# A change to a kernel

A Trainium2 kernel in raw Bass. Each change is traced through the code before it is run; then its result is given, and at the end why.

## The inputs

From the reference program:

~~~python
D_MODEL = 1024
BATCH = 1
SEQ = 512
DEPTH = 1
GRID_W = 64
CTX_LEN = 256
HEAD_DIM = 64
A_Q_HEADS = D_MODEL // (2 * HEAD_DIM)
A_KV_HEADS = A_Q_HEADS // 4
B_Q_HEADS = D_MODEL // (2 * HEAD_DIM)
B_KV_HEADS = B_Q_HEADS // 4
A_Q_DIM = A_Q_HEADS * HEAD_DIM
A_KV_DIM = A_KV_HEADS * HEAD_DIM
B_Q_DIM = B_Q_HEADS * HEAD_DIM
B_KV_DIM = B_KV_HEADS * HEAD_DIM
PROJ_SIZES = (A_Q_DIM, A_KV_DIM, A_KV_DIM, B_Q_DIM, B_KV_DIM, B_KV_DIM)
IN_DIM = A_Q_DIM + 2 * A_KV_DIM + B_Q_DIM + 2 * B_KV_DIM
MIX_DIM = A_Q_DIM + B_Q_DIM
WINDOW = 128
BLOCK = 128
ROPE_THETA = 10000.0
N_GROUPS = 4
EXPERTS_PER_GROUP = 8
N_EXPERTS = N_GROUPS * EXPERTS_PER_GROUP
TOP_K_IN_GROUP = 2
EXPERT_FF = D_MODEL // 2
EPS = 1e-6
NEG_INF = -1e30
kernel_name = 'hymba_style_dual_attention_hier_moe_dit'
_drawn_inputs = setup_inputs
def setup_inputs(seed: int = 0) -> dict:
    key = jax.random.key(seed)
    ks = jax.random.split(key, 24)
    L, D = DEPTH, D_MODEL
    def normal(k, shape, scale):
        return jax.random.normal(k, shape, dtype=jnp.float32) * scale
    def gain(k, shape):
        return 1.0 + normal(k, shape, 0.02)
    return {
        'x': normal(ks[0], (BATCH, SEQ, D), 1.0),
        'c': normal(ks[1], (BATCH, D), 1.0),
        'ctx': normal(ks[2], (BATCH, CTX_LEN, D), 1.0),
        'c_ctx': normal(ks[3], (D,), 1.0),
        'w_mod': normal(ks[4], (L, D, 6 * D), 0.5 * D ** -0.5),
        'b_mod': normal(ks[5], (L, 6 * D), 0.02),
        'attn_pre_norm': gain(ks[6], (L, D)),
        'attn_post_norm': gain(ks[7], (L, D)),
        'w_in': normal(ks[8], (L, D, IN_DIM), D ** -0.5),
        'a_sink': normal(ks[9], (L, A_Q_HEADS), 0.5),
        'b_q_norm': gain(ks[10], (L, HEAD_DIM)),
        'b_k_norm': gain(ks[11], (L, HEAD_DIM)),
        'a_out_norm': gain(ks[12], (L, A_Q_DIM)),
        'b_out_norm': gain(ks[13], (L, B_Q_DIM)),
        'w_out': normal(ks[14], (L, MIX_DIM, D), MIX_DIM ** -0.5),
        'ffn_pre_norm': gain(ks[15], (L, D)),
        'ffn_post_norm': gain(ks[16], (L, D)),
        'w_group': normal(ks[17], (L, D, N_GROUPS), D ** -0.5),
        'b_group': normal(ks[18], (L, N_GROUPS), 0.01),
        'w_router': normal(ks[19], (L, D, N_EXPERTS), D ** -0.5),
        'b_router': normal(ks[20], (L, N_EXPERTS), 0.01),
        'w_gate': normal(ks[21], (L, N_EXPERTS, D, EXPERT_FF), D ** -0.5),
        'w_up': normal(ks[22], (L, N_EXPERTS, D, EXPERT_FF), D ** -0.5),
        'w_down': normal(ks[23], (L, N_EXPERTS, EXPERT_FF, D), EXPERT_FF ** -0.5),
    }
def setup_inputs(seed=0):
    import zlib
    import numpy as np
    out = dict(_drawn_inputs(seed))
    spreads = {}
    factors = {'attn_pre_norm': 3.969,
     'attn_post_norm': 3.997,
     'a_sink': 8.0,
     'b_q_norm': 8.0,
     'b_k_norm': 8.0,
     'a_out_norm': 3.803,
     'b_out_norm': 4.438,
     'ffn_post_norm': 8.0,
     'b_router': 4.312}
    for name, (base, spread) in spreads.items():
        noise = np.random.default_rng([zlib.crc32(name.encode()), seed]).standard_normal(out[name].shape)
        drawn = base * np.exp(spread * noise) if base else spread * noise
        out[name] = jnp.asarray(drawn.astype(out[name].dtype))
    for name, factor in factors.items():
        out[name] = (out[name] * factor).astype(out[name].dtype)
    return out
~~~

## The kernel

This version passes the check below. Parts that the changes do not touch are left out, as marked.

~~~python
import numpy as np
import concourse.bass as bass
from concourse import mybir
from contextlib import ExitStack
F32 = mybir.dt.float32
F32R = mybir.dt.float32r
BF16 = mybir.dt.bfloat16
I32 = mybir.dt.int32
ALU = mybir.AluOpType
ACT = mybir.ActivationFunctionType
AX = mybir.AxisListType
P = 128
D = 1024
SEQ, CTX = 512, 256
NT, NC = SEQ // P, CTX // P
KEYS = SEQ + CTX
NKB = KEYS // P
KD = D // P
IN_DIM = 1536
HD = 64
# ... lines 21 to 28 left out
CHUNK = 512
NMOD = 6 * D // CHUNK
# ... lines 31 to 33 left out
SCALE = HD ** -0.5
# ... lines 35 to 38 left out
for _name, _width in (("ident", P), ("cos", NT * HD), ("sin", NT * HD), ("selb", P), ("sel2", 2),
# ... lines 40 to 44 left out
def shape_constants():
# ... lines 46 to 50 left out
    axis = HD // 2
    inv = (THETA ** (-np.arange(0, axis, 2, dtype=np.float32) / axis)).astype(np.float32)
    tok = np.arange(SEQ)
    ang = np.concatenate([(tok // GRID_W).astype(np.float32)[:, None] * inv,
                          (tok % GRID_W).astype(np.float32)[:, None] * inv], axis=1)
    cos = np.repeat(np.cos(ang), 2, axis=1).reshape(NT, P, HD)
    sin = np.repeat(np.sin(ang), 2, axis=1).reshape(NT, P, HD)
# ... lines 58 to 60 left out
    put("selb", np.repeat((np.arange(P) % 32 == 0)[:, None], P, axis=1))
    put("sel2", np.stack([np.arange(P) % 32 == 0, np.arange(P) % 32 == 1], axis=1))
# ... lines 63 to 69 left out
def backbone_layer(nc, x, c, ctx_tok, c_ctx, w_mod, b_mod, attn_pre, attn_post, w_in, a_sink, bq_norm, bk_norm,
                   a_out, b_out, w_out, ffn_pre, ffn_post, w_group, b_group, w_router, b_router,
                   w_gate, w_up, w_down, cst_dram, out):
    KB = 1024
# ... lines 74 to 76 left out
    def at(name, shape, dt, off):
        return nc.alloc_sbuf_tensor_at(name, shape, dt, offset=BASE + off)
# ... lines 79 to 85 left out
    mslot = [at(f"mslot{j}", [P, KD, CHUNK], F32, 16 * KB * j) for j in range(4)]
    Q = at("Q", [P, HEADS, SEQ], F32R, 32 * KB)
    junk_in = at("junk_in", [P, D], F32, 144 * KB)
    V = at("V", [P, NKB, KVH * HD], F32, 64 * KB)
    pn = at("pn", [P, IN_DIM], F32, 70 * KB)
    QS = at("QS", [P, HEADS, 2 * HD], F32R, 76 * KB)
    rope_tmp = at("rope_tmp", [P, 2, 10, HD], F32, 76 * KB)
    KS = at("KS", [P, KVH, 2, 2 * HD], F32R, 84 * KB)
    gains = at("gains", [P, 10, HD], F32, 88 * KB)
# ... lines 95 to 100 stand in the diff
    junk = at("junk", [P, D], F32, 72 * KB)
    grp_junk = at("grp_junk", [P, 512], F32, 166 * KB)
    end_junk = at("end_junk", [P, D], F32, 120 * KB)
    mixg = at("mixg", [P, D], F32, 16 * KB)
    mixA = at("mixA", [P, D], F32, 76 * KB)
    oT = [at(f"oT{g}", [P, KD // 2, SEQ], F32, o * KB) for g, o in enumerate((24, 40))]
    win = at("win", [P, KD, IN_DIM], F32, 96 * KB)
    wout = at("wout", [P, KD, D], F32, 96 * KB)
    onat = at("onat", [P, NT, D], F32, 128 * KB)
    h2T = at("h2T", [P, KD, SEQ], F32, 128 * KB)
    hT = at("hT", [P, KD, KEYS], F32, 144 * KB)
# ... lines 112 to 119 left out
    xT = at("xT", [P, KD, P], F32, 112 * KB)
# ... lines 121 to 170 left out
    wr = keep("wr", [P, KD, NG + NE], F32)
# ... lines 172 to 175 left out
    modcol = keep("modcol", [P, 4, 2, KD], F32)
# ... lines 177 to 180 left out
    bss = keep("bss", [P, 10], F32)
# ... lines 182 to 194 left out
    with ctx:
        PS = ctx.enter_context(nc.psum_tensor("PS", [P, 8, CHUNK], F32))
        def sem(name):
            return ctx.enter_context(nc.semaphore(name))
        (x_in, stage_in, cst_in, small_in, rowgain_in, w_out_in, x_again, outs) = map(sem, (
            "x_in", "stage_in", "cst_in", "small_in", "rowgain_in", "w_out_in", "x_again", "outs"))
        wmod_in = [sem(f"wmod_in{j}") for j in range(4)]
        w_in_in = [sem(f"w_in_in{n}") for n in range(3)]
        slot_full = [sem(f"slot_full{j}_{h}") for j in range(6) for h in range(2)]
        slot_used = [sem(f"slot_used{j}_{h}") for j in range(6) for h in range(2)]
        (act_own, dve_own, pool_own, bf_ready, spad_zero, cols_done, spad_ready, ncol_ready, in_sq, in_rstd, xn_ready,
         mod_done, modrow_ready, modx_done, modx_taken, xt_done, hTx_ready, hTc_ready, qkv_done,
         pn_ready, bsq_ready, brstd_ready, roped, high_ready, heads_ready, stk_t) = map(sem, (
            "act_own", "dve_own", "pool_own", "bf_ready", "spad_zero", "cols_done", "spad_ready", "ncol_ready",
            "in_sq", "in_rstd", "xn_ready", "mod_done", "modrow_ready", "modx_done", "modx_taken",
            "xt_done", "hTx_ready", "hTc_ready", "qkv_done", "pn_ready", "bsq_ready", "brstd_ready",
            "roped", "high_ready", "heads_ready", "stk_t"))
        stk_evac = [sem("stk_evac_act"), sem("stk_evac_dve")]
# ... lines 213 to 228 left out
        end_ready = [sem("end_first_ready"), sem("end_second_ready")]
        final_added, y_half, bmod_in, sum_ready, ta_ready, ctx_in, xtx_out, xtc_out = map(sem, (
            "final_added", "y_half", "bmod_in", "sum_ready", "ta_ready", "ctx_in", "xtx_out", "xtc_out"))
        last_split, last_scat, row_done, row_taken, mixg_ready, x1_ready = map(sem, (
            "last_split", "last_scat", "row_done", "row_taken", "mixg_ready", "x1_ready"))
        block = ctx.enter_context(nc.Block())
# ... lines 235 to 241 stand in the diff
            for g in GROUPS[ti]:
                STK[ti, g] = len(STK)
        def stk_count(upto, parity):
            return (upto + 1 - parity) // 2
        UNITS = [(pr, qt, hh) for pr in range(8) for qt in range(NT) for hh in range(2)]
        def window(pr, qt):
            return (max(0, qt - 1), min(NT - 1, qt + 1)) if pr < 4 else (0, NT - 1)
        def score_span(pr, qt):
            lo, hi = window(pr, qt)
            n = (hi - lo + 1) * P
# ... lines 252 to 254 left out
        def heads_evac(ti, parity, eng, copy):
            for g in GROUPS[ti]:
                n = STK[ti, g]
                if n % 2 != parity:
                    continue
                eng.wait_ge(stk_t, n + 1)
                src = PS[:, 3 * (TURN.index(ti) % 2) + g % 3, :]
                cols = slice(ti * P, (ti + 1) * P)
                if g < 4:
                    copy(Q[:, 4 * g:4 * g + 4, cols], src.rearrange("p (h t) -> p h t", h=4)).then_inc(stk_evac[parity], 1)
                else:
                    v = 2 * (g - 4)
                    copy(K[:, v:v + 2, :, cols],
                         src.rearrange("p (v o t) -> p v o t", v=2, o=2)).then_inc(stk_evac[parity], 1)
# ... lines 269 to 274 left out
        def _(sp):
# ... lines 276 to 290 left out
            for n in range(3):
                sp.dma_start(win[:, :, n * 512:(n + 1) * 512],
                             w_in[0][:, n * 512:(n + 1) * 512].rearrange("(k p) n -> p k n", p=P)
                             ).then_inc(w_in_in[n], 16)
            for i in range(4, NMOD):
# ... lines 296 to 312 left out
            sp.wait_ge(qkv_done, 3 * NT + 2 * NC)
# ... lines 314 to 344 left out
        def _(pe):
            mm, tr = nc.tensor.matmul, nc.tensor.transpose
# ... lines 347 to 349 left out
            def mod_chunk(i):
                pe.wait_ge(wmod_in[mod_slot(i)], 16 if i < 4 else 16 * ((i - 4) // 2 + 2))
                if i:
                    pe.wait_ge(modrow_ready, i)
                for kk in range(2):
                    for g in range(4):
                        mm(PS[32 * g:32 * g + 32, 6, :], spad[:, 2 * g + kk, :], mslot[mod_slot(i)][:, 2 * g + kk, :],
                           start=(kk == 0), stop=(kk == 1 and g > 0))
                mm(PS[0:32, 6, :], ident[0:NMOD, i:i + 1].to_broadcast([NMOD, 32]), bmod[:, :],
                   start=False, stop=True).then_inc(mod_done, 1)
            def mod_spread(i):
                pe.wait_ge(modrow_ready, i + 1)
                if i:
                    pe.wait_ge(modx_taken, i)
                else:
                    pe.wait_ge(ncol_ready, 1)
                if i // 2 in (2, 5):
                    last = mm(PS[:, 7, :], k_("selb"), modrow[:, :], start=True, stop=True)
                else:
                    for b in range(4):
                        last = mm(PS[:, 7, 2 * b:2 * b + 2], modrow[:, b * P:(b + 1) * P], k_("sel2"),
                                  start=True, stop=True)
                last.then_inc(modx_done, 1)
# ... lines 373 to 384 left out
            for i in (0, 1):
                mod_chunk(i)
                mod_spread(i)
            pe.wait_ge(xn_ready, NT + NC)
            x_transposes(range(0, KD // 2))
            mod_chunk(2)
            x_transposes(range(KD // 2, KD))
            mod_spread(2)
            mod_chunk(3)
# ... lines 394 to 428 stand in the diff
                        pe.wait_ge(stk_evac[(n - 3) % 2], (n - 3) // 2 + 1)
                    for q in range(4):
# ... lines 431 to 436 stand in the diff
                    last = mm(PS[:, 5, 0:NG + NE], modcol[:, 2, 0, k:k + 1].to_broadcast([P, P]), wr[:, k, :],
                              start=(k == 0), stop=(k == KD - 1))
# ... lines 439 to 453 stand in the diff
            pe.wait_ge(stk_evac[1], stk_count(len(STK), 1))
            pe.wait_ge(modx_taken, NMOD)
            pe.wait_ge(bf_ready, 1)
            def scores(u):
                pr, qt, hh = UNITS[u]
                if u >= 2:
                    pe.wait_ge(p_ready, u - 1)
                kv, h = kv_head(pr), 2 * pr + hh
                lo, hi = window(pr, qt)
# ... lines 463 to 466 left out
                if end <= CHUNK:
                    o = S[:, 0:end].rearrange("p (a n) -> p a n", a=2)
                    a = lo * P // CTX
                    keys = lambda part: K[:, kv, part, :].rearrange("p (c n) -> p c n", n=CTX)[:, a::2 - a, :]
                else:
                    o = S[:, off:CHUNK]
                    keys = lambda part: K[:, kv, part, lo * P:(hi + 1) * P]
                mm(o, q, keys(0), start=True, stop=False)
                last = mm(o, q, keys(1), start=False, stop=not masks)
                for m, jb in masks:
                    at_ = off + (jb - lo) * P
                    last = mm(S[:, at_:at_ + P], identb[:, :], maskw[:, m, :], start=False, stop=(m, jb) == masks[-1])
                if end > CHUNK:
                    mm(S[:, CHUNK:end], q, K[:, kv, 0, SEQ:], start=True, stop=False)
                    last = mm(S[:, CHUNK:end], q, K[:, kv, 1, SEQ:], start=False, stop=True)
                last.then_inc(sc_done, 1)
            def prob_transposes(u):
                pr, qt, hh = UNITS[u]
                lo, hi = window(pr, qt)
                pe.wait_ge(p_ready, u + 1)
                if u:
                    pe.wait_ge(ptl_ready, u)
                    pe.wait_ge(ptc_ready, u)
                off, end = score_span(pr, qt)
                for n in range(hi - lo + 1):
                    tr(PS[:, 4, n * P:(n + 1) * P], Pb[:, u % 4, off + n * P:off + (n + 1) * P], ident)
                for n in range(2):
                    last = tr(PS[:, 5, n * P:(n + 1) * P], Pb[:, u % 4, end - CTX + n * P:end - CTX + (n + 1) * P], ident)
                last.then_inc(pt_done, 1)
            def values(pr, n):
# ... lines 497 to 504 left out
                for hh in range(2):
                    last = mm(PS[64 * hh:64 * hh + 64, 6, q0:q1], V[:, kb, kv * HD:(kv + 1) * HD],
# ... lines 507 to 518 left out
                for qt in range(NT):
                    last = tr(PS[:, 7, qt * P:(qt + 1) * P], onat[:, qt, pr * P:(pr + 1) * P], ident)
                last.then_inc(ont_done, 1)
            scores(0)
            scores(1)
            for u, (pr, qt, hh) in enumerate(UNITS):
                if pr >= 4:
# ... lines 526 to 535 stand in the diff
                    o_transposes(pr - 1)
            for n in range(NKB):
                values(7, n)
            o_again(6)
            def out_project(ti, g, halves=(0, 1)):
                for n in halves:
                    if ti and n == 0:
# ... lines 543 to 545 left out
                    for k in range(KD // 2):
                        last = mm(PS[:, 4 + 2 * g + n, :], oT[g][:, k, ti * P:(ti + 1) * P],
                                  wout[:, 4 * g + k, n * 512:(n + 1) * 512], start=(k == 0), stop=(k == KD // 2 - 1))
                    if n:
                        last.then_inc(proj_done[g], 1)
            def h2_transposes(ti):
# ... lines 552 to 555 left out
                for k in range(KD):
                    last = tr(PS[:, k // 4, (k % 4) * P:(k % 4 + 1) * P], x1[:, ti, k * P:(k + 1) * P], ident)
                last.then_inc(h2t_done, 1)
            def logits(ti):
# ... lines 560 to 562 left out
                for k in range(KD):
                    last = mm(PS[:, 2, ti * w:(ti + 1) * w], h2T[:, k, ti * P:(ti + 1) * P], wr[:, k, :],
                              start=(k == 0), stop=(k == KD - 1))
# ... lines 566 to 585 left out
            for ti in range(NT):
                for tj in range(ti + 1):
                    mm(PS[:, 3, ti * NE:(ti + 1) * NE], beforeb[:, :] if tj == ti else onesb[:, :],
                       maskb[:, tj, :], start=(tj == 0), stop=(tj == ti))
            for tj in range(NT):
                last = mm(PS[:, 3, NT * NE:(NT + 1) * NE], onesb[:, :], maskb[:, tj, :], start=(tj == 0), stop=(tj == NT - 1))
            last.then_inc(pos_done, 1)
            SCAT_BANKS = (6, 7, 5)
            def gather(n, ks=range(KD)):
                if 0 in ks:
                    pe.wait_ge(M_ready, n + 1)
                for k in ks:
                    for part in range(3):
                        for ti in range(NT):
                            last = mm(PS[:, k // 4, (k % 4) * P:(k % 4 + 1) * P],
# ... lines 601 to 605 left out
            def scatter(s, bank, done):
# ... lines 607 to 609 left out
                mm(o, lhs, yH[:, half], start=True, stop=False)
                mm(o, lhs, yL[:, half], start=False, stop=True).then_inc(done, 1)
            def product(m, it, between=None):
                for k in range(KD):
# ... lines 614 to 618 left out
                    for e in range(2):
                        last = mm(PS[CAP * e:CAP * (e + 1), 3 + m, :], xT[:, k, CAP * e:CAP * (e + 1)],
                                  slot[j][:, e, k % 4, :], start=(k == 0), stop=(k == KD - 1))
# ... lines 622 to 625 left out
            def expert_pair(it, more=True):
# ... lines 627 to 651 left out
                if more:
                    gather(it + 1, range(6, KD))
                pe.wait_ge(hidT_ready, it + 1)
                for f in range(KF):
                    pe.wait_ge(slot_full[8 + f], 16 * it + 16)
                    for n in range(2):
                        for e in range(2):
                            last = mm(PS[CAP * e:CAP * (e + 1), 6 + n, :], hidT[:, f, CAP * e:CAP * (e + 1)],
# ... lines 660 to 680 left out
        def _(act):
# ... lines 682 to 692 left out
            act.dma_start(gains[:, 0, :], spread(bq_norm[0], [P, HD])).then_inc(small_in, 16)
            act.dma_start(gains[:, 8, :], spread(bk_norm[0], [P, HD])).then_inc(small_in, 16)
# ... lines 695 to 700 left out
            def mod_row(i):
                act.wait_ge(mod_done, i + 1)
                if i:
                    act.wait_ge(modx_done, i)
                fn(modrow[:, :], PS[:, 6, :], ACT.Copy).then_inc(modrow_ready, 1)
            mod_row(0)
# ... lines 707 to 716 left out
            def ctx_out(ks):
                for k in ks:
                    act.wait_ge(xt_done, k + 1)
                    fn(hT[:, k, SEQ:], PS[:, 2 * (k % 3) + 1, 0:CTX], ACT.Copy).then_inc(xtc_out, 1)
            mod_row(1)
            ctx_out(range(0, KD // 2))
            mod_row(2)
            ctx_out(range(KD // 2, KD))
            mod_row(3)
            act.wait_ge(modx_taken, 4)
            act.wait_ge(xtc_out, KD)
            for k in range(KD):
                fn(hT[:, k, SEQ:], hT[:, k, SEQ:], ACT.Identity,
                   bias=modcol[:, 0, 1, k:k + 1], scale=modcol[:, 1, 1, k:k + 1]).then_inc(hTc_ready, 1)
            def heads_out(t):
                ti = TURN[t]
                if t:
                    act.wait_ge(heads_ready, 2 * t)
# ... lines 735 to 740 stand in the diff
                    else:
                        fn(pn[:, 512 + 768 * n:768 + 768 * n], PS[:, b + n, 0:256], ACT.Copy).then_inc(pn_ready, 1)
                    if t in MODS and n < 2:
                        mod_row(MODS[t] + n)
# ... lines 745 to 755 stand in the diff
                       pg[:, :, 0:512].rearrange("p g (h d) -> p g h d", d=HD), ACT.Copy)
                for g in range(2):
# ... lines 758 to 763 stand in the diff
            heads_evac(TURN[LAST_TURN], 0, act, act_copy)
            def context_probs(u):
                pr, qt, hh = UNITS[u]
                act.wait_ge(pt_done, u + 1)
                if pr >= 2:
                    act.wait_ge(av_done, pr - 1)
                fn(PT[pr % 2][:, hh, 4:6, qt * P:(qt + 1) * P], PS[:, 5, 0:CTX].rearrange("p (b t) -> p b t", b=2),
                   ACT.Copy).then_inc(ptc_ready, 1)
# ... lines 772 to 789 left out
            for u, (pr, qt, hh) in enumerate(UNITS):
                off, end = score_span(pr, qt)
                if u and pr >= 4:
                    context_probs(u - 1)
                act.wait_ge(nm_ready, u + 1)
                if u >= 4:
                    act.wait_ge(pt_done, u - 3)
# ... lines 797 to 807 stand in the diff
                    oT_out(pr - 2)
                if 44 <= u < 44 + NT:
                    group_squares(0, [u - 44])
            context_probs(len(UNITS) - 1)
            oT_out(6)
            o_copy(7)
            def mix_a(ti):
# ... lines 815 to 854 left out
            def xT_upper(n):
                act.wait_ge(gx_done, n * 2 + 2)
                for k in range(4, KD):
# ... lines 858 to 860 left out
            def expert_pair(it, more=True):
# ... lines 862 to 867 left out
                for n, done in enumerate((y_half, slot_used[11])):
                    act.wait_ge(done, it + 1)
# ... lines 870 to 889 left out
        def _(dve):
            V_ = nc.vector
            tt, ts, cp = V_.tensor_tensor, V_.tensor_scalar, V_.tensor_copy
            own = [0]
            def then(ins):
                own[0] += 1
                ins.then_inc(dve_own, 1)
                dve.wait_ge(dve_own, own[0])
# ... lines 898 to 903 left out
            V_.memset(onesb[:, :], 1.0).then_inc(bf_ready, 1)
            dve.wait_ge(spad_ready, 2)
            cp(ncol[:, :], PS[:, 7, 16:40]).then_inc(ncol_ready, 1)
            def mod_take(i):
                dve.wait_ge(modx_done, i + 1)
                part, half = i // 2, i % 2
                if part in (2, 5):
                    g = (g1p if part == 2 else g2p)[:, half * CHUNK:(half + 1) * CHUNK]
                    dve.wait_ge(rowgain_in, 32)
                    tt(g, PS[:, 7, :], g, ALU.mult).then_inc(modx_taken, 1)
                    return
                which = {0: 0, 1: 1, 3: 2, 4: 3}[part]
                for who in range(2):
                    src = PS[:, 7, 0:8].rearrange("p (b w) -> p b w", w=2)[:, :, who]
                    dst = modcol[:, which, who, 4 * half:4 * half + 4]
                    if which % 2 == 0:
                        last = cp(dst, src)
                    else:
                        base = 8 * (which // 2) + 4 * half
                        last = V_.scalar_tensor_tensor(out=dst, in0=src, scalar=1.0, in1=ncol[:, base:base + 4],
                                                       op0=ALU.add, op1=ALU.mult)
                last.then_inc(modx_taken, 1)
            dve.wait_ge(ncol_ready, 1)
            mod_take(0)
            dve.wait_ge(in_rstd, 1)
            for ti in range(NT):
                ts(xin[:, ti, :], xin[:, ti, :], rstd[:, S_IN + ti:S_IN + ti + 1], None, ALU.mult).then_inc(xn_ready, 1)
            mod_take(1)
            for k in range(KD):
                dve.wait_ge(xt_done, k + 1)
                cp(hT[:, k, 0:SEQ], PS[:, 2 * (k % 3), :]).then_inc(xtx_out, 1)
            dve.wait_ge(xtx_out, KD)
            for i in (2, 3):
                mod_take(i)
                dve.wait_ge(modx_taken, i + 1)
                for k in range(4 * (i - 2), 4 * (i - 1)):
                    ts(hT[:, k, 0:SEQ], hT[:, k, 0:SEQ], modcol[:, 1, 0, k:k + 1], modcol[:, 0, 0, k:k + 1],
                       ALU.mult, ALU.add).then_inc(hTx_ready, 1)
            dve.wait_ge(small_in, SMALL)
# ... lines 943 to 960 stand in the diff
                pg = pn[:, :].rearrange("p (g s) -> p g s", g=2)
                if latent:
                    then(last)
                    qk = pg[:, :, 0:640].rearrange("p g (h d) -> p g h d", d=HD)
                    qk2 = pg[:, :, 0:640].rearrange("p g (h i w) -> p g h i w", i=HD // 2, w=2)
                    tm2 = rope_tmp[:, :, :, :].rearrange("p g h (i w) -> p g h i w", w=2)
                    a = CST["sin"][0] + ti * HD
                    sn = cst[:, a:a + HD].rearrange("p (o q i w) -> p o q i w", o=1, q=1, w=2)
                    a = CST["cos"][0] + ti * HD
                    cs = cst[:, a:a + HD].rearrange("p (o q d) -> p o q d", o=1, q=1).to_broadcast([P, 2, 10, HD])
                    for w in range(2):
                        last = tt(tm2[:, :, :, :, w], qk2[:, :, :, :, 1 - w],
                                  sn[:, :, :, :, w].to_broadcast([P, 2, 10, HD // 2]), ALU.mult)
                    then(last)
# ... lines 975 to 980 stand in the diff
                        tt(QS[:, 8 * g:8 * g + 8, HD:], pg[:, g, 0:512].rearrange("p (h d) -> p h d", d=HD),
                           QS[:, 8 * g:8 * g + 8, 0:HD].bitcast(F32), ALU.subtract)
                for g in range(2):
                    src = pg[:, g, 512:640].rearrange("p (v o d) -> p v o d", v=2, o=1).to_broadcast([P, 2, 2, HD])
                    last = tt(KS[:, 2 * g:2 * g + 2, 1, :].rearrange("p v (o d) -> p v o d", o=2), src,
                              KS[:, 2 * g:2 * g + 2, 0, :].rearrange("p v (o d) -> p v o d", o=2).bitcast(F32),
                              ALU.subtract)
                last.then_inc(heads_ready, 1)
            for t in range(NT + NC):
                heads(t)
# ... lines 991 to 1002 stand in the diff
                nb = hi - lo + 1
                dve.wait_ge(pt_done, u + 1)
                if pr >= 2:
                    dve.wait_ge(av_done, pr - 1)
                cp(PT[pr % 2][:, hh, lo:hi + 1, qt * P:(qt + 1) * P],
                   PS[:, 4, 0:nb * P].rearrange("p (b t) -> p b t", b=nb)).then_inc(ptl_ready, 1)
            def o_natural(pr):
# ... lines 1010 to 1012 left out
                if pr < 4:
                    dve.wait_ge(sink_ready, 8 * (pr + 1))
                    then(tt(den, rsp, esn[:, 8 * pr:8 * pr + 8], ALU.add))
                    rsp = den
                then(V_.reciprocal(den, rsp))
                dve.wait_ge(ot_done, pr + 1)
                r = den.rearrange("p (q h o) -> p q h o", h=2, o=1).to_broadcast([P, NT, 2, HD])
                tt(onat[:, :, pr * P:(pr + 1) * P].rearrange("p q (h d) -> p q h d", h=2),
                   PS[:, 7, :].rearrange("p (q h d) -> p q h d", q=NT, h=2), r, ALU.mult).then_inc(onat_ready, 1)
            dve.wait_ge(qkv_done, 3 * NT + 2 * NC)
            for u, (pr, qt, hh) in enumerate(UNITS):
# ... lines 1024 to 1026 left out
                then(V_.tensor_reduce(out=mx[:, u % 2:u % 2 + 1], in_=S[:, off:end], axis=AX.X, op=ALU.max))
# ... lines 1028 to 1031 left out
                if pr < 4:
                    h = 2 * pr + hh
                    ts(nm[:, u % 8:u % 8 + 1], mx[:, u % 2:u % 2 + 1], -SCALE, neg_sink[:, h:h + 1],
                       ALU.mult, ALU.min).then_inc(nm_ready, 1)
                else:
                    ts(nm[:, u % 8:u % 8 + 1], mx[:, u % 2:u % 2 + 1], -SCALE, None, ALU.mult).then_inc(nm_ready, 1)
                if u:
                    latent_probs(u - 1)
                if u == 6:
                    for k in range(KD):
                        ts(wr[:, k, :], wr[:, k, :], modcol[:, 3, 0, k:k + 1], None, ALU.mult)
# ... lines 1043 to 1050 left out
            def low_part(ti):
                dve.wait_ge(mid_cut, ti + 1)
                tt(xparts[:, 2, ti, :], rest_tmp[:, :], xparts[:, 1, ti, :], ALU.subtract).then_inc(parts_ready, 1)
            dve.wait_ge(grp_rstd, 2)
            dve.wait_ge(x_again, 16)
            for ti in range(NT):
# ... lines 1057 to 1062 left out
                V_.scalar_tensor_tensor(out=mix_tmp[:, :], in0=PS[:, 6:8, :].rearrange("p b n -> p (b n)"),
                                        scalar=rstd[:, n:n + 1], in1=mixA[:, :], op0=ALU.mult, op1=ALU.add
# ... lines 1065 to 1068 left out
                tt(mixg[:, :], mix_tmp[:, :], g1p[:, :], ALU.mult).then_inc(mixg_ready, 1)
# ... lines 1070 to 1073 left out
                V_.scalar_tensor_tensor(out=x1[:, ti, :], in0=mixg[:, :],
                                        scalar=rstd[:, S_MIX + ti:S_MIX + ti + 1], in1=x1[:, ti, :],
                                        op0=ALU.mult, op1=ALU.add).then_inc(x1_ready, 1)
# ... lines 1077 to 1081 left out
                tt(rest_tmp[:, :], xn2[:, ti % 2, :], xparts[:, 0, ti, :], ALU.subtract).then_inc(rest_ready, 1)
# ... lines 1083 to 1087 left out
            for ti in range(NT):
                last = V_.scalar_tensor_tensor(out=lg[:, ti, :], in0=PS[:, 2, ti * w:(ti + 1) * w],
                                               scalar=rstd[:, S_FFN + ti:S_FFN + ti + 1], in1=rbias[:, :],
                                               op0=ALU.mult, op1=ALU.add)
            then(last)
            def col(v, n):
                return v[:, :].rearrange("p (t o) -> p t o", o=1).to_broadcast([P, NT, n])
            def first_max(one_hot, top, values, n):
                tmp = one_hot
                rev = k_("rev")[:, EPG - n:EPG].rearrange("p (o n) -> p o n", o=1).to_broadcast([P, NT, n])
                then(V_.tensor_reduce(out=top[:, :], in_=values, axis=AX.X, op=ALU.max))
                then(tt(tmp[:, :, :], values, col(top, n), ALU.is_equal))
                then(tt(tmp[:, :, :], tmp[:, :, :], rev, ALU.mult))
                then(V_.tensor_reduce(out=mt_[:, :], in_=tmp[:, :, :], axis=AX.X, op=ALU.max))
                then(tt(one_hot[:, :, :], tmp[:, :, :], col(mt_, n), ALU.is_equal))
            gl = lg[:, :, 0:NG]
            first_max(ohg, gmax, gl, NG)
            tt(g1t[:, :, :], gl, col(gmax, NG), ALU.subtract).then_inc(gdiff, 1)
            el = lg[:, :, NG:].rearrange("p t (g e) -> p t g e", g=NG)
            then(tt(picked[:, :, :, :], el,
                    ohg[:, :, :].rearrange("p t (g o) -> p t g o", o=1).to_broadcast([P, NT, NG, EPG]), ALU.mult))
            then(V_.tensor_reduce(out=es[:, :, :], in_=picked[:, :, :, :].rearrange("p t g e -> p t e g"),
                                  axis=AX.X, op=ALU.add))
            first_max(oh1, m1, es[:, :, :], EPG)
            then(V_.scalar_tensor_tensor(out=e1t[:, :, :], in0=oh1[:, :, :], scalar=NEG, in1=es[:, :, :],
                                         op0=ALU.mult, op1=ALU.add))
            first_max(oh2, m2, e1t[:, :, :], EPG)
            tt(mt_[:, :], m2[:, :], m1[:, :], ALU.subtract).then_inc(d21_ready, 1)
            then(tt(mke[:, :, :], oh1[:, :, :], oh2[:, :, :], ALU.add))
# ... lines 1117 to 1119 left out
            tt(maskb[:, :, :].rearrange("p t (g e) -> p t g e", g=NG), gsel, by_group(mke), ALU.mult).then_inc(mask_ready, 1)
            tt(maskf[:, :, :].rearrange("p t (g e) -> p t g e", g=NG), gsel, by_group(mke), ALU.mult)
            V_.memset(cw[:, :, NE:], 0.0)
            then(V_.memset(slotval[:, :, NE:], -1.0))
            dve.wait_ge(pos_done, 1)
            then(V_.scalar_tensor_tensor(out=slotval[:, :, 0:NE],
                                         in0=PS[:, 3, 0:NT * NE].rearrange("p (t n) -> p t n", t=NT), scalar=1.0,
                                         in1=maskf[:, :, :], op0=ALU.add, op1=ALU.mult))
            ts(slotval[:, :, 0:NE], slotval[:, :, 0:NE], -1.0, None, ALU.add).then_inc(shifted, 1)
            def expert_weights():
                dve.wait_ge(gexp_ready, 1)
                then(V_.tensor_reduce(out=gsum[:, :], in_=gexp[:, :, :], axis=AX.X, op=ALU.add))
                then(V_.reciprocal(gw[:, :], gsum[:, :]))
                dve.wait_ge(e21_ready, 1)
                then(ts(w2t[:, :], e21[:, :], 1.0, None, ALU.add))
                then(V_.reciprocal(w1t[:, :], w2t[:, :]))
                then(tt(w1t[:, :], w1t[:, :], gw[:, :], ALU.mult))
                then(tt(w2t[:, :], w1t[:, :], e21[:, :], ALU.mult))
# ... lines 1138 to 1143 left out
            def match(pair):
                sv = slotval[:, :, bass.ds(pair * 2, 2)].rearrange("p t (e o) -> p t e o", o=1).to_broadcast([P, NT, 2, CAP])
                io = k_("iota").rearrange("p (o q c) -> p o q c", o=1, q=1).to_broadcast([P, NT, 2, CAP])
                tt(M[:, :, :, :], io, sv, ALU.is_equal).then_inc(M_ready, 1)
            def weigh(pair, n):
                dve.wait_ge(M_ready, n + 1)
                cv = cw[:, :, bass.ds(pair * 2, 2)].rearrange("p t (e o) -> p t e o", o=1).to_broadcast([P, NT, 2, CAP])
                tt(MW[:, :, :, :], M[:, :, :, :], cv, ALU.mult).then_inc(MW_ready, 1)
# ... lines 1152 to 1157 left out
            def expert_pair(pair, it, more=True):
# ... lines 1159 to 1162 left out
                for s in range(8):
                    dve.wait_ge(scat_done, it * 8 + (s + 1))
                    a = acc[:, s // 2, s % 2 * CHUNK:(s % 2 + 1) * CHUNK]
                    tt(a, PS[:, (6, 7, 5)[s % 3], :], a, ALU.add).then_inc(acc_added, 1)
                dve.wait_ge(mwt_done, it + 1)
                ts(MT[:, :], PS[:, 2, :], 0.0, None, ALU.not_equal)
                V_.tensor_reduce(out=wslot[:, :], in_=PS[:, 2, :], axis=AX.X, op=ALU.add).then_inc(mt_ready, 1)
# ... lines 1170 to 1172 left out
                V_.scalar_tensor_tensor(out=hid[:, :], in0=gate_act[:, :], scalar=wslot[:, :], in1=PS[:, 4, :],
                                        op0=ALU.mult, op1=ALU.mult).then_inc(hid_ready, 1)
# ... lines 1175 to 1198 left out
            with dve.If(fullest > CAP):
                with dve.Fori(1, ROUNDS) as r:
                    with dve.If(fullest > r * CAP):
                        dve.wait_ge(shifted, r)
                        ts(slotval[:, :, :], slotval[:, :, :], float(-CAP), None, ALU.add).then_inc(shifted, 1)
# ... lines 1204 to 1207 left out
            cp(bss[:, 1:2], bss[:, 1:2]).then_inc(last_split, 1)
            for ti in range(NT):
                dve.wait_ge(last_scat, 2 * (ti + 1))
                a = acc[:, ti, :]
                tt(a, PS[:, 2 * ti:2 * ti + 2, :].rearrange("p b n -> p (b n)"), a, ALU.add).then_inc(final_added, 1)
            for ti in range(NT):
                dve.wait_ge(end_rstd, ti + 1)
                a = acc[:, ti, :]
                V_.scalar_tensor_tensor(out=a, in0=a, scalar=rstd[:, S_END + ti:S_END + ti + 1], in1=g2p[:, :],
                                        op0=ALU.mult, op1=ALU.mult).then_inc(end_scaled, 1)
                dve.wait_ge(end_scaled, ti + 1)
                if ti >= NT // 2:
                    tt(a, a, x1[:, ti, :], ALU.add).then_inc(end_ready[1], 1)
        @block.gpsimd
        def _(pool):
# ... lines 1223 to 1226 left out
            def inverse_root(n, sums, means, roots, a, b, done):
                G.tensor_scalar(means[:, a:b], sums[:, a:b], 1.0 / n, EPS, ALU.mult, ALU.add).then_inc(pool_own, 1)
                own[0] += 1
                pool.wait_ge(pool_own, own[0])
                G.tensor_tensor(roots[:, a:b], means[:, a:b], k_("half")[:, 0:1].to_broadcast([P, b - a]),
                                ALU.pow).then_inc(done, 1)
            pool.wait_ge(in_sq, NT + NC)
            inverse_root(D, ss, ms, rstd, S_IN, S_IN + 6, in_rstd)
            for t, ti in enumerate(TURN):
                pool.wait_ge(bsq_ready, t + 1)
# ... lines 1237 to 1259 left out
            for ti in range(NT // 2):
                pool.wait_ge(end_scaled, ti + 1)
                G.tensor_tensor(acc[:, ti, :], acc[:, ti, :], x1[:, ti, :], ALU.add).then_inc(end_ready[0], 1)
# ... lines 1263 to 1280 left out
~~~

## The check

Each version is built for the chip and then run in the instruction-level simulator with its race detector on. The run must end, and the outputs must be finite and agree with the reference within bounds. A version can fail by a data race, a semaphore race, a deadlock, NaN or inf, wrong values, a read of memory that it has not written, or a refusal by the build. The simulator fills memory that was never written with NaN and refuses most reads of bytes that still belong to an earlier tile.

## Change 1, to the kernel above

~~~diff
--- before.py
+++ after.py
@@ -95,6 +95,7 @@
     bmod = at("bmod", [NMOD, CHUNK], F32, 88 * KB + 2560)
     modrow = at("modrow", [P, CHUNK], F32, 88 * KB + 2560 + 2048)
     spad = at("spad", [P, KD, 32], F32, 88 * KB + 2560 + 4096)
+    ctx_tmp = at("ctx_tmp", [P, 2, HD], F32, 88 * KB + 2560 + 4096 + 1024)
     PT = [at(f"PT{j}", [P, 2, NKB, SEQ], F32, o * KB) for j, o in enumerate((70, 0))]
     mix_tmp = at("mix_tmp", [P, D], F32, 64 * KB)
     rest_tmp = at("rest_tmp", [P, D], F32, 68 * KB)
@@ -235,7 +236,8 @@
         GROUPS = {ti: (range(6) if ti < NT else range(4, 6)) for ti in range(NT + NC)}
         TURN = [0, 1, NT, 2, 3, NT + 1]
         LAST_TURN = len(TURN) - 1
-        MODS = {1: 4, 3: 6, 4: 8}
+        MODS = {1: 4, 4: 8}
+        SHADOW = {2: 6, 5: 10}
         BANKS = [3 if ti < NT else 2 for ti in TURN]
         STK = {}
         for ti in TURN:
@@ -394,35 +396,10 @@
             mod_spread(3)
             pe.wait_ge(xtx_out, KD)
             pe.wait_ge(xtc_out, KD)
-            def project(t):
-                ti = TURN[t]
-                if t >= 2:
-                    done = STK[TURN[t - 2], 5] + 1
-                    pe.wait_ge(stk_evac[0], stk_count(done, 0))
-                    pe.wait_ge(stk_evac[1], stk_count(done, 1))
-                if ti == NT:
-                    pe.wait_ge(hTc_ready, KD)
-                b = 3 * (t % 2)
-                for n in range(BANKS[t]):
-                    if t == 0:
-                        pe.wait_ge(w_in_in[n], 16)
-                    o, lo, hi = ((PS[:, b + n, :], 512 * n, 512 * n + 512) if ti < NT
-                                 else (PS[:, b + n, 0:256], 512 + 768 * n, 768 + 768 * n))
-                    for k in range(KD):
-                        if t == 0 and n == 0:
-                            pe.wait_ge(hTx_ready, k + 1)
-                        last = mm(o, hT[:, k, ti * P:(ti + 1) * P], win[:, k, lo:hi], start=(k == 0), stop=(k == KD - 1))
-                    last.then_inc(qkv_done, 1)
-                    if t in MODS and n < 2:
-                        if n:
-                            mod_spread(MODS[t])
-                        mod_chunk(MODS[t] + n)
-                if t in MODS:
-                    mod_spread(MODS[t] + 1)
-            def head_transposes(t):
+            def head_transposes(t, groups=None):
                 ti = TURN[t]
                 pe.wait_ge(heads_ready, 2 * (t + 1))
-                for g in GROUPS[ti]:
+                for g in groups or GROUPS[ti]:
                     n = STK[ti, g]
                     b = 3 * (t % 2) + g % 3
                     if g >= 3 and ti < NT:
@@ -431,6 +408,36 @@
                         src = QS[:, 4 * g + q, :] if g < 4 else KS[:, 2 * (g - 4) + q // 2, q % 2, :]
                         last = tr(PS[:, b, q * P:(q + 1) * P], src.bitcast(F32), ident)
                     last.then_inc(stk_t, 1)
+            def project(t):
+                ti = TURN[t]
+                if ti == NT:
+                    pe.wait_ge(hTc_ready, KD)
+                b = 3 * (t % 2)
+                for n in range(BANKS[t]):
+                    if t == 0:
+                        pe.wait_ge(w_in_in[n], 16)
+                    if t >= 2:
+                        for g in range(3 + n, 6 if n == BANKS[t] - 1 else 4 + n):
+                            if g in GROUPS[TURN[t - 2]]:
+                                done = STK[TURN[t - 2], g]
+                                pe.wait_ge(stk_evac[done % 2], done // 2 + 1)
+                    o, lo, hi = ((PS[:, b + n, :], 512 * n, 512 * n + 512) if ti < NT
+                                 else (PS[:, b + n, 0:256], 512 + 768 * n, 768 + 768 * n))
+                    for k in range(KD):
+                        if t == 0 and n == 0:
+                            pe.wait_ge(hTx_ready, k + 1)
+                        last = mm(o, hT[:, k, ti * P:(ti + 1) * P], win[:, k, lo:hi], start=(k == 0), stop=(k == KD - 1))
+                        if k == KD - 1:
+                            last.then_inc(qkv_done, 1)
+                        if t in MODS and n == 2 and k == 1:
+                            mod_spread(MODS[t] + 1)
+                        groups = GROUPS[TURN[t - 1]]
+                        if t and n == 2 and k >= 2 and k - 2 < len(groups):
+                            head_transposes(t - 1, [groups[k - 2]])
+                    if t in MODS and n < 2:
+                        if n:
+                            mod_spread(MODS[t])
+                        mod_chunk(MODS[t] + n)
             def router_row():
                 pe.wait_ge(small_in, SMALL)
                 for k in range(KD):
@@ -439,15 +446,17 @@
                 last.then_inc(row_done, 1)
             for t in range(NT + NC):
                 project(t)
+                if t in SHADOW:
+                    mod_spread(SHADOW[t])
+                    mod_chunk(SHADOW[t] + 1)
                 if t == LAST_TURN:
-                    mod_spread(NMOD - 2)
-                    mod_chunk(NMOD - 1)
                     router_row()
-                if t:
+                if t and BANKS[t] == 2:
                     head_transposes(t - 1)
-                if t == LAST_TURN - 1:
-                    mod_chunk(NMOD - 2)
-            mod_spread(NMOD - 1)
+                if t in SHADOW:
+                    mod_spread(SHADOW[t] + 1)
+                if t + 1 in SHADOW:
+                    mod_chunk(SHADOW[t + 1])
             pe.wait_ge(row_taken, 1)
             head_transposes(LAST_TURN)
             pe.wait_ge(stk_evac[0], stk_count(len(STK), 0))
@@ -526,10 +535,10 @@
                     prob_transposes(u)
                 if u + 2 < len(UNITS):
                     scores(u + 2)
+                if pr < 4:
+                    prob_transposes(u)
                 if pr and 1 <= u % 8 <= 6:
                     values(pr - 1, u % 8 - 1)
-                if pr < 4:
-                    prob_transposes(u)
                 if pr >= 2 and u % 8 == 3:
                     o_again(pr - 2)
                 if pr and u % 8 == 7:
@@ -735,6 +744,8 @@
                 b = 3 * (t % 2)
                 done = sum(BANKS[:t])
                 for n in range(BANKS[t]):
+                    if t and n == 2:
+                        heads_evac(TURN[t - 1], 0, act, act_copy)
                     act.wait_ge(qkv_done, done + n + 1)
                     if ti < NT:
                         fn(pn[:, n * 512:(n + 1) * 512], PS[:, b + n, :], ACT.Copy).then_inc(pn_ready, 1)
@@ -745,11 +756,10 @@
                 act.wait_ge(pn_ready, done + BANKS[t])
                 pg = pn[:, :].rearrange("p (g s) -> p g s", g=2)
                 fn(V[:, ti, :].rearrange("p (g s) -> p g s", g=2), pg[:, :, 640:768], ACT.Copy).then_inc(heads_ready, 1)
-                if t:
+                if t and BANKS[t] == 2:
                     heads_evac(TURN[t - 1], 0, act, act_copy)
-                if t == LAST_TURN - 1:
-                    mod_row(NMOD - 2)
-                    mod_row(NMOD - 1)
+                if t + 1 in SHADOW:
+                    mod_row(SHADOW[t + 1])
                 act.wait_ge(roped, t + 1)
                 if ti < NT:
                     fn(QS[:, :, 0:HD].rearrange("p (g h) d -> p g h d", g=2),
@@ -758,6 +768,8 @@
                     src = pg[:, g, 512:640].rearrange("p (v o d) -> p v o d", v=2, o=1).to_broadcast([P, 2, 2, HD])
                     last = fn(KS[:, 2 * g:2 * g + 2, 0, :].rearrange("p v (o d) -> p v o d", o=2), src, ACT.Copy)
                 last.then_inc(high_ready, 1)
+                if t + 1 in SHADOW:
+                    mod_row(SHADOW[t + 1] + 1)
             act_copy = lambda o, i: fn(o, i, ACT.Copy)
             for t in range(NT + NC):
                 heads_out(t)
@@ -797,11 +809,11 @@
                 S = PS[:, 2 * (u % 2):2 * (u % 2) + 2, :].rearrange("p b n -> p (b n)")
                 fn(Pb[:, u % 4, off:end], S[:, off:end], ACT.Exp, bias=nm[:, u % 8:u % 8 + 1], scale=SCALE,
                    accum_out=rs[:, u:u + 1]).then_inc(p_ready, 1)
+                if u and pr < 4:
+                    context_probs(u - 1)
                 if pr < 4:
                     h = 2 * pr + hh
                     fn(esn[:, u:u + 1], sink[:, h:h + 1], ACT.Exp, bias=nm[:, u % 8:u % 8 + 1]).then_inc(sink_ready, 1)
-                if u and pr < 4:
-                    context_probs(u - 1)
                 if u % 8 == 7 and pr:
                     o_copy(pr - 1)
                 if pr >= 2 and u % 8 == 4:
@@ -943,18 +955,25 @@
             then(ts(neg_sink[:, :], sink[:, :], -1.0, None, ALU.mult))
             cp(gains[:, 1:8, :], gains[:, 0:1, :].to_broadcast([P, 7, HD]))
             then(cp(gains[:, 9, :], gains[:, 8, :]))
+            def heads_squares(t):
+                dve.wait_ge(pn_ready, sum(BANKS[:t + 1]))
+                if TURN[t] < NT:
+                    n0, tmp = 0, rope_tmp[:, 0, :, :]
+                    if t:
+                        dve.wait_ge(stk_t, STK[TURN[t - 1], 5] + 1)
+                else:
+                    n0, tmp = 8, ctx_tmp[:, :, :]
+                bh = pn[:, 768 + 64 * n0:768 + 640].rearrange("p (h d) -> p h d", d=HD)
+                then(tt(tmp, bh, bh, ALU.mult))
+                V_.tensor_reduce(out=bss[:, n0:10], in_=tmp, axis=AX.X, op=ALU.add).then_inc(bsq_ready, 1)
             def heads(t):
                 ti = TURN[t]
                 latent = ti < NT
-                dve.wait_ge(pn_ready, sum(BANKS[:t + 1]))
-                if t:
-                    dve.wait_ge(stk_t, STK[TURN[t - 1], 5] + 1)
                 n0 = 0 if latent else 8
                 nb = 10 - n0
                 bh = pn[:, 768 + 64 * n0:768 + 640].rearrange("p (h d) -> p h d", d=HD)
-                tmp = rope_tmp[:, 0, n0:10, :]
-                then(tt(tmp, bh, bh, ALU.mult))
-                V_.tensor_reduce(out=bss[:, n0:10], in_=tmp, axis=AX.X, op=ALU.add).then_inc(bsq_ready, 1)
+                if latent:
+                    heads_squares(t)
                 dve.wait_ge(brstd_ready, t + 1)
                 then(tt(bh, bh, brs[:, n0:10].rearrange("p (h o) -> p h o", o=1).to_broadcast([P, nb, HD]), ALU.mult))
                 last = tt(bh, bh, gains[:, n0:10, :], ALU.mult)
@@ -975,6 +994,8 @@
                     then(tt(qk, qk, cs, ALU.mult))
                     last = tt(qk, qk, rope_tmp[:, :, :, :], ALU.add)
                 last.then_inc(roped, 1)
+                if t:
+                    dve.wait_ge(stk_t, STK[TURN[t - 1], 5] + 1)
                 dve.wait_ge(high_ready, t + 1)
                 if latent:
                     for g in range(2):
@@ -991,12 +1012,16 @@
                 if t + 1 in MODS:
                     mod_take(MODS[t + 1])
                     mod_take(MODS[t + 1] + 1)
+                if t in SHADOW:
+                    mod_take(SHADOW[t] + 1)
+                if t + 1 in SHADOW:
+                    mod_take(SHADOW[t + 1])
                 if t == LAST_TURN - 1:
-                    mod_take(NMOD - 2)
                     dve.wait_ge(row_done, 1)
                     tt(rbias[:, :], PS[:, 5, 0:NG + NE], rbias[:, :], ALU.add).then_inc(row_taken, 1)
+                if t < LAST_TURN and TURN[t + 1] >= NT:
+                    heads_squares(t + 1)
                 heads_evac(TURN[t], 1, dve, cp)
-            mod_take(NMOD - 1)
             def latent_probs(u):
                 pr, qt, hh = UNITS[u]
                 lo, hi = window(pr, qt)
~~~

### Trace

1. Hunks in order.
   - New SBUF buffer `ctx_tmp` [P,2,64] F32.
   - `MODS` loses turn 3; new `SHADOW = {2: 6, 5: 10}`.
   - PE: `head_transposes` takes a group list. `project` waits per bank on `stk_evac` and interleaves `mod_spread` (bank 7) and the previous turn's transposes into the n == 2 matmuls.
   - PE turn loop: chunks 6 and 7 move around the first context turn; chunks 10 and 11 keep their places around the second.
   - PE attention: `prob_transposes(u)` goes before `values` for pr < 4.
   - ACT: `heads_evac` moves before the n == 2 copy on three-bank turns; `mod_row` of the shadow chunks is placed around `roped`; `context_probs` goes before the `esn` exp.
   - DVE: `heads_squares` is split off, context squares go to `ctx_tmp`, a `stk_t` wait follows `roped`, and `mod_take` calls are replaced.

2. Space of `ctx_tmp`. The offset is 88 KB + 7680 and the size is 2·64·4 = 512, so it ends at exactly 96 KB, where `win` begins. `spad` starts at 88 KB + 6656, is 8·32·4 = 1024 long, and ends at +7680. `PT[0]` covers 70 to 94 KB. No printed buffer live in this phase shares these bytes; lines 112 to 119 are left out. Its first write is `tt(tmp, bh, bh)`, and `then` waits for completion before the reduce reads it.

3. Numbering. TURN = 0,1,4,2,3,5 and BANKS = 3,3,2,3,3,2. STK by turn: 0–5, 6–11, 12–13, 14–19, 20–25, 26–27. Group 5 is always odd (5, 11, 13, 19, 25, 27), so DVE evacuates it.

4. Do the weaker waits in `project` protect the banks? Bank b+n last held groups n and n+3 of turn t-2. For t=2: n=0 waits for group 3 (done=3, `stk_evac[1]` ≥ 2), and n=1 waits for groups 4 and 5 (`stk_evac[0]` ≥ 3, `stk_evac[1]` ≥ 3). Group 0 shares bank 0 with group 3, whose transpose already waited `stk_evac[(n - 3) % 2]`. For t=4 the earlier turn is context: groups 4 and 5 sit in banks 1 and 2 and are waited at n=1 and n=2. Bank 0 last held project(2)'s output. ACT's copy of it precedes the V copy, and `head_transposes(2)` inside project(3) waited `heads_ready` 6, which includes that V copy. Each bank is free when it is rewritten.

5. Interleaving inside one accumulation. In project(1), n=2, the matmul goes to bank 5, `mod_spread(5)` to bank 7 and `head_transposes(0)` to banks 0–2. The Trainium skill's PSUM page says a `first_mm` clears only its own bank, so bank 5's sum survives. `qkv_done` rides on the k == 7 matmul itself.

6. Can project(1) lock up? PE at k=1 needs `modrow_ready` 6 and `modx_taken` 5. ACT's heads_out(1) issues mod_row(4) and mod_row(5) after n=0 and n=1, before its n == 2 evacuation. DVE, after heads(0), issues mod_take(4), mod_take(5), then its odd evacuation. Transposes at k=2..7: group 3 waits for evacuation 0 (ACT, now in its evacuation), group 4 for evacuation 1 (DVE), group 5 for evacuation 2. `heads_ready` 2 came earlier. ACT then waits `qkv_done` 6, which follows at k=7. The chain runs forward.

7. Turn 2, a middle trip. After project(1) PE issues chunk 6. ACT's heads_out(1) does V, mod_row(6) (`mod_done` 7, `modx_done` 6), waits `roped` 2, raises `high_ready` 2, then mod_row(7), needing chunk 7. PE reaches chunk 7 after project(2) and spread(6). Project(2) needs only turn 0's evacuations, finished above; spread(6) needs `modx_taken` 6, already given. `head_transposes(1)` needs `heads_ready` 4: heads(1) waits `high_ready` 2, raised before mod_row(7). DVE then does mod_take(6), heads_squares(2) on `pn_ready` 8, then the odd evacuation. ACT copies turn 2's `pn` after mod_row(7) and `heads_ready` 4, so `pn_ready` 8 arrives without the transposes. DVE reaches its evacuation, ACT its own, and groups 3 to 5 proceed. Spread(7) has modrow 8 and `modx_taken` 7; DVE takes it after heads(2). No cycle.

8. The removed wait: context squares no longer wait for `stk_t`, and ACT writes `KS` after `roped`. Could ACT overwrite `KS` while `head_transposes(1)` group 5 reads it? ACT's own evacuation covers only `stk_t` ≥ 11. But DVE ran `heads_evac(TURN[1], 1, ...)` before heads(2), and for n=11 that executes `eng.wait_ge(stk_t, n + 1)`, 12. The `roped` increment comes later on DVE, so ACT's `roped` 3 carries it. Turn 5 likewise goes through n=25. For latent turns, `heads_squares` keeps the wait before it writes `rope_tmp`, which overlays `QS`.

9. `bss`, `brs` and `pn` under early squares. heads(1) waited `brstd_ready` 2 and its `brs` product ended under `then`, so writing `bss[:, 8:10]` and raising `bsq_ready` 3 is late enough for the pool. Turn 2's `pn` copies wait `heads_ready` 4, after heads(1)'s last read. The V columns 1408:1536 do not meet the context `bh` columns 1280:1408.

10. Turns 3 to 5. Project(3) transposes groups 4 and 5 at k=2,3, and the ACT and DVE evacuations match. Turn 4 repeats step 6 with mods 8 and 9; spread(8) waits `modx_taken` 8, so `modcol[:, 2]` is complete before `router_row`. At turn 5: chunk 10, project(5), spread(10), chunk 11, `router_row`, `head_transposes(4)`, spread(11). `mod_row(10)` precedes `roped` 5 on ACT and mod_row(11) follows `high_ready` 5. DVE takes 10, waits `row_done`, raises `row_taken`, squares turn 5, evacuates; then heads(5), mod_take(11). `router_row`'s bank 5 held groups 16 and 19; project(5) at n=1 waits for 19, whose transpose waited for 16. `head_transposes(LAST_TURN)` reuses bank 5 only after `row_taken`. All twelve mods are made and taken in order.

11. Attention order. `prob_transposes(u)` needs `p_ready` u+1 and both evacuations of u-1; none needs this trip's `values`. For u=17, evacuating unit 16 later needs `av_done` 1, and values(0) ended at u=14. On ACT, context_probs(u-1) needs `pt_done` u, issued one trip earlier. `esn` still reads `nm[:, u % 8]` before exp(u+1), while DVE reuses that slot at u+8, behind `p_ready` u+7. The waits inside `values` (lines 497 to 504) are left out.

12. Operands: [P,2,64] against [P,2,64], reduced to [P,2], all SBUF fp32 on DVE, in bounds.

13. Weighing. No fault follows from the printed lines. The riskiest access is ACT's write of `KS` on a context turn once the squares stop waiting; it is closed by `eng.wait_ge(stk_t, n + 1)` for the odd group 5 in DVE's preceding `heads_evac`. Residual doubt lies in the unprinted SP loads and buffers. The forecast is that the version will pass.

Verdict before the run: it passes the check (chance of passing: 88 in 100).

### Result

The version passed the check.

## Why change 1 passed

A near version failed with a data race:

~~~text
PsumBankConflict: PSUM bank conflict (core 0): PE WRITE(PS) and the earlier DVE READ(PS) both use PSUM bank 5, partitions 0-31, and nothing orders them: the earlier instruction is DVE instruction #99 and engine PE is only synchronized with DVE instructions through #98.
Prior Instruction I-4173 : DVE TensorCopy wait:S[stk_t]>=20 out=[dt.float32r@K_90_set+3328:[[6144, 128], [768, 4], [1, 128]]] in=[dt.float32@PS_set+2560:[[4096, 128], [1, 512]]]  update:S[stk_evac_dve]++1
[cut]
~~~

From that version to this one (the hunks that bear on the fault; 8 others are left out):

~~~diff
--- before.py
+++ after.py
@@ -415,7 +417,9 @@
                     if t == 0:
                         pe.wait_ge(w_in_in[n], 16)
-                    if t >= 2 and (TURN[t - 2], 3 + n) in STK:
-                        done = STK[TURN[t - 2], 3 + n]
-                        pe.wait_ge(stk_evac[done % 2], done // 2 + 1)
+                    if t >= 2:
+                        for g in range(3 + n, 6 if n == BANKS[t] - 1 else 4 + n):
+                            if g in GROUPS[TURN[t - 2]]:
+                                done = STK[TURN[t - 2], g]
+                                pe.wait_ge(stk_evac[done % 2], done // 2 + 1)
                     o, lo, hi = ((PS[:, b + n, :], 512 * n, 512 * n + 512) if ti < NT
                                  else (PS[:, b + n, 0:256], 512 + 768 * n, 768 + 768 * n))
~~~

The weakest place is bank 5 at the last turn. TURN[3] leaves its group 5 (n = 19) there and DVE evacuates it, but `project(5)` has only two banks, 3 and 4. `router_row` then writes `PS[:, 5, 0:NG + NE]`. The line that keeps this right is `range(3 + n, 6 if n == BANKS[t] - 1 else 4 + n)`: at t = 5, n = 1 it covers groups 4 and 5, so PE waits for `stk_evac[1]` ≥ 10.

The near version waited only for `3 + n`, that is n = 17 and n = 18. Its message names a DVE TensorCopy with `S[stk_t]>=20`, which is n = 19, in bank 5, and says PE knew DVE only one instruction short of it. The PE instruction is cut off; it is likely `router_row`. `mod_spread(10)` gives no cover, because its `modx_taken` 10 comes from `mod_take(9)`, before that evacuation.

The kernel before the change waited for `stk_count(20, 1)` = 10 at the start of `project(5)`. The deciding rule is the message's: two engines on one PSUM bank need an order. The Trainium skill's PSUM page agrees, giving a collision per bank and 32-partition quadrant. The near version on a chip: not run.

The trace in hindsight. The forecast was right. Step 10 decided it: "project(5) at n=1 waits for 19, whose transpose waited for 16". Recounted, TURN[3] holds 14 to 19, and 19 // 2 + 1 = 10 on `stk_evac[1]`; that is exactly the wait the near version lacked. Step 13 ranked the `KS` write as riskiest instead; the near run shows bank 5 was the place that broke. No step's conclusion is false, but step 7's "Project(2) needs only turn 0's evacuations" leaves out the unchanged `pe.wait_ge(hTc_ready, KD)`, which ACT meets before `heads_out(0)`. Step 2 rested partly on left-out lines 112 to 119, step 11 on 497 to 504, and step 11's `nm` reuse on the unprinted DVE lines after `UNITS`. The pass settles these for the simulator only.

To carry over. When one wait for all of an earlier turn's PSUM evacuations is split into a wait per bank, check turns that write fewer banks: the bank they skip still needs its wait before the next writer, here `router_row`.
